# A change to a kernel

A Trainium2 kernel in Tile for eight cores. Each change is traced through the code before it is run; then its result is given, and at the end why.

## The inputs

From the reference program:

~~~python
D_MODEL = 1024
BATCH = 1
SEQ = 2048
DEPTH = 1
MEM_LEN = 256
SB_HEADS = 4
SB_HEAD_DIM = 128
SB_WIDTH = SB_HEADS * SB_HEAD_DIM
Q_BLOCK = 128
POOL_WINDOWS = (2, 4, 8, 16)
POOL_GROUPS = 4
POOL_GROUP_DIM = 128
POOL_WIDTH = POOL_GROUPS * POOL_GROUP_DIM
LRU_BLOCKS = 8
LRU_BLOCK_DIM = 64
LRU_WIDTH = LRU_BLOCKS * LRU_BLOCK_DIM
CONV_WIDTH = 4
LRU_C = 8.0
XA_HEADS = 4
XA_HEAD_DIM = 128
XA_WIDTH = XA_HEADS * XA_HEAD_DIM
N_BRANCH = 4
BRANCH_WIDTH = 512
DN_ALPHA = (2 * DEPTH) ** 0.25
DN_BETA = (8 * DEPTH) ** -0.25
LN_EPS = 1e-5
SPLIT_SIZES = (SB_WIDTH, SB_WIDTH, SB_WIDTH, SB_WIDTH, POOL_WIDTH, POOL_WIDTH, LRU_WIDTH, LRU_WIDTH, XA_WIDTH, XA_WIDTH, N_BRANCH * D_MODEL)
IN_WIDTH = 10 * 512 + N_BRANCH * D_MODEL
kernel_name = 'hybrid_stickbreak_pool_rglru_memxattn'
~~~

The reference program's inputs, by name, type and shape, before any split over the cores:

~~~text
x: bfloat16 [1, 2048, 1024]
mem: bfloat16 [1, 256, 1024]
w_in: bfloat16 [1, 1024, 9216]
w_pool: bfloat16 [1, 4, 128, 128]
pool_scale: bfloat16 [1, 512]
conv_w: bfloat16 [1, 4, 512]
conv_b: bfloat16 [1, 512]
w_rg: bfloat16 [1, 8, 64, 64]
b_rg: bfloat16 [1, 512]
w_ig: bfloat16 [1, 8, 64, 64]
b_ig: bfloat16 [1, 512]
lru_L: bfloat16 [1, 512]
w_mem_kv: bfloat16 [1, 1024, 1024]
w_branch: bfloat16 [1, 4, 512, 1024]
w_out: bfloat16 [1, 1024, 1024]
ln_g: bfloat16 [1, 1024]
ln_b: bfloat16 [1, 1024]
~~~

## The kernel

This version passes the check below.

~~~python
import math
from contextlib import ExitStack
import ml_dtypes
import numpy as np
import concourse.bass as bass
import concourse.tile as tile
from concourse import mybir
from concourse.replica_groups import (
    PhysicalAddress,
    get_dma_mask_from_physical,
    logical_to_physical_core_id,
)
from concourse.kernels.custom_comms.mesh import (
    tile_mesh_allgather_device,
    tile_mesh_alltoall_device,
)
AF = mybir.ActivationFunctionType
ALU = mybir.AluOpType
AX = mybir.AxisListType
BF = mybir.dt.bfloat16
F32 = mybir.dt.float32
ET = mybir.EngineType
GROUPS = [list(range(8))]
MESH = ("core_a", "core_b", "hbm")
SQ, SK, SV, GSB, UP, GP, UL, GL, QX, GX = range(10)
def input_shard_spec():
    return {"x": (None, MESH, None), "w_mem_kv": (None, None, MESH)}
def zipg(*gens):
    gens = list(gens)
    while gens:
        for q in list(gens):
            try:
                yield next(q)
            except StopIteration:
                gens.remove(q)
def to_rank0(tc, cc, dst, src, store, chunks, before, after):
    for arm in tc.SwitchCoreId([ET.Pool, ET.SP], n=128):
        rank = arm.logical % 8
        base = arm.logical - rank
        to = logical_to_physical_core_id(base)
        masks = {
            r: get_dma_mask_from_physical(logical_to_physical_core_id(base + r), to)
            for r in range(1, 8)
        }
        if rank == 0:
            cc.wait_entry_barrier(synchronizes=[dst])
            for a, b in before:
                store(a, b, True)
        for i, (sem, a, b) in enumerate(chunks):
            if rank == 0:
                cc.wait_inc(
                    sem, sum(m.bit_count() for m in masks.values()), acquire=[dst[:, :, a:b]]
                )
                store(a, b, False)
                if i == 0:
                    for a_, b_ in after:
                        store(a_, b_, True)
            else:
                pa = PhysicalAddress.from_phys(to)
                cc.remote_dma(
                    dst[:, rank, a:b], src[:, a:b],
                    remote_sem=sem, pid=pa.pnc, routing_id=pa.rid,
                    dma_engine_mask=masks[rank],
                )
class Filler:
    def __init__(self, gens):
        self.gens = list(gens)
        self.bal = 0.0
    def run(self, us):
        self.bal += us
        while self.bal > 0 and self.gens:
            try:
                self.bal -= next(self.gens[0])
            except StopIteration:
                self.gens.pop(0)
    def drain(self):
        while self.gens:
            for _ in self.gens[0]:
                pass
            self.gens.pop(0)
def kernel(tc, ins, outs):
    nc = tc.nc
    out_d = outs[0]
    x_d, mem_d, w_in_d = ins["x"][0], ins["mem"][0], ins["w_in"][0]
    scale = 1.0 / math.sqrt(128.0)
    alpha = 2.0 ** 0.25
    yc = 1.0 / (4.0 * alpha)
    eps = 1e-5 / (alpha * alpha)
    with ExitStack() as st:
        cp = st.enter_context(tc.sbuf_pool(name="const", bufs=1))
        wp = st.enter_context(tc.sbuf_pool(name="w", bufs=5))
        pp = st.enter_context(tc.sbuf_pool(name="persist", bufs=1))
        zp = st.enter_context(tc.sbuf_pool(name="zz", bufs=1))
        tp = st.enter_context(tc.sbuf_pool(name="tmp", bufs=2))
        ps = st.enter_context(tc.psum_pool(name="ps", bufs=4))
        psA = st.enter_context(tc.psum_pool(name="psA", bufs=2))
        psO = st.enter_context(tc.psum_pool(name="psO", bufs=2))
        st.enter_context(
            tc.manual_schedule(engines={ET.PE, ET.Activation, ET.DVE, ET.SP})
        )
        g = nc.gpsimd
        v_ = nc.vector
        xA = pp.tile([128, 1024], BF, name="xA")
        xB = pp.tile([128, 1024], BF, name="xB")
        nc.sync.dma_start(out=xA[:], in_=x_d[0:128, :])
        nc.sync.dma_start(out=xB[:], in_=x_d[128:256, :])
        def wsec(i, halves=1):
            t = wp.tile([128, 8, 512], BF, name=f"w{i}", tag="w")
            n = 512 // halves
            for h in range(halves):
                nc.sync.dma_start(
                    out=t[:, :, h * n : h * n + n],
                    in_=w_in_d[:, i * 512 + h * n : i * 512 + h * n + n].rearrange(
                        "(k p) c -> p k c", p=128
                    ),
                )
            return t
        wk = wsec(SK, 2)
        wv = wp.tile([128, 8, 512], BF, name="wv", tag="w")
        for h in range(2):
            nc.sync.dma_start(
                out=wv[:, h * 4 : h * 4 + 4, :],
                in_=w_in_d[h * 512 : h * 512 + 512, SV * 512 : SV * 512 + 512].rearrange(
                    "(k p) c -> p k c", p=128
                ),
            )
        pv = cp.tile([36, 128], BF, name="pv")
        for i, key in enumerate(("pool_scale", "conv_b", "b_rg", "b_ig", "lru_L")):
            nc.sync.dma_start(
                out=pv[i * 4 : i * 4 + 4, :], in_=ins[key][0].rearrange("(t p) -> t p", p=128)
            )
        nc.sync.dma_start(
            out=pv[20:36, :], in_=ins["conv_w"][0].rearrange("j (t p) -> (j t) p", p=128)
        )
        wq = wsec(SQ, 2)
        wl = wsec(UL)
        wpool = cp.tile([128, 4, 128], BF, name="wpool")
        wri = cp.tile([128, 2, 4, 128], BF, name="wri")
        mn = tp.tile([128, 2, 1024], BF, name="mn", tag="aa", bufs=1)
        wm = tp.tile([128, 8, 128], BF, name="wm", tag="th1", bufs=1)
        nc.sync.dma_start(out=mn[:], in_=mem_d.rearrange("(b p) c -> p b c", p=128))
        nc.sync.dma_start(
            out=wm[:], in_=ins["w_mem_kv"][0].rearrange("(k p) c -> p k c", p=128)
        )
        wup = wp.tile([128, 8, 512], BF, name="wup", tag="w")
        def load_up(h):
            c_ = UP * 512 + h * 256
            return nc.sync.dma_start(
                out=wup[:, :, h * 256 : h * 256 + 256],
                in_=w_in_d[:, c_ : c_ + 256].rearrange("(k p) c -> p k c", p=128),
            )
        load_up(0)
        ident = cp.tile([128, 128], BF, name="ident")
        ones = cp.tile([128, 128], BF, name="ones")
        zeros = cp.tile([128, 512], BF, name="zeros")
        Um = cp.tile([128, 128], BF, name="Um")
        Uo = cp.tile([128, 128], BF, name="Uo")
        mk = cp.tile([128, 1], F32, name="mk")
        NEGo = cp.tile([128, 64], F32, name="NEGo")
        M0o = tp.tile([128, 64], F32, name="M0o", tag="xt_", bufs=2)
        M1o = tp.tile([128, 64], F32, name="M1o", tag="xt_", bufs=2)
        M0 = cp.tile([128, 64], F32, name="M0")
        M1 = cp.tile([128, 64], F32, name="M1")
        NEG = cp.tile([128, 64], F32, name="NEG")
        oh = cp.tile([128, 8], F32, name="oh")
        npid0 = cp.tile([128, 1], F32, name="npid0")
        spar = cp.tile([128, 1], F32, name="spar")
        epst = cp.tile([128, 1], F32, name="epst")
        v_.memset(zeros[:], 0.0)
        v_.memset(ones[:], 1.0)
        g.affine_select(
            out=ident[:], in_=ones[:], pattern=[[-1, 128]], compare_op=ALU.is_equal,
            fill=0.0, base=0, channel_multiplier=1,
        )
        pid = nc.partition_id()
        g.affine_select(
            out=Um[:], in_=ones[:], pattern=[[-1, 128]], compare_op=ALU.is_ge,
            fill=0.0, base=0, channel_multiplier=1,
        )
        def row127(out, in_, n, fill):
            g.affine_select(
                out=out, in_=in_, pattern=[[0, n]], compare_op=ALU.is_ge,
                fill=fill, base=126, channel_multiplier=-1,
            )
        row127(Uo[:], Um[:], 128, 0.0)
        g.memset(Uo[:, 127:128], 1.0)
        g.memset(Uo[:, 0:1], 0.0)
        g.memset(Uo[0:1, :], 1.0)
        g.affine_select(
            out=mk[:], in_=ones[:, 0:1], pattern=[[0, 1]], compare_op=ALU.is_ge,
            fill=0.0, base=-127, channel_multiplier=1,
        )
        g.affine_select(
            out=M0[:], in_=ones[:, 0:64], pattern=[[1, 64]], compare_op=ALU.is_gt,
            fill=0.0, base=0, channel_multiplier=-1,
        )
        g.affine_select(
            out=M1[:], in_=ones[:, 0:64], pattern=[[1, 64]], compare_op=ALU.is_gt,
            fill=0.0, base=64, channel_multiplier=-1,
        )
        for mo, m in ((M0o, M0), (M1o, M1)):
            row127(mo[:], m[:], 64, 1.0)
            g.memset(mo[0:1, :], 0.0)
        g.memset(M0o[:, 0:1], 0.0)
        g.memset(epst[:], eps)
        g.memset(oh[:], 0.0)
        g.memset(wri[:], 0.0)
        wu_ = ps.tile([128, 512], F32, name="warm", tag="mm")
        for i in range(6):
            nc.tensor.matmul(
                wu_[:], lhsT=zeros[:, 0:128], rhs=zeros[:], start=True, stop=True
            )
        xT = pp.tile([128, 8, 272], BF, name="xT")
        for blk, xt in ((0, xA), (1, xB)):
            for hf in range(2):
                pt = ps.tile([128, 4, 128], BF, name="pt", tag="mm")
                for k in range(4):
                    kk = hf * 4 + k
                    nc.tensor.transpose(
                        pt[:, k, :], xt[:, kk * 128 : (kk + 1) * 128], ident[:]
                    )
                o = xT[:, hf * 4 : hf * 4 + 4, blk * 128 + 16 : blk * 128 + 144]
                if hf == 0:
                    v_.tensor_copy(o, pt[:])
                else:
                    nc.scalar.copy(o, pt[:])
        hs = tp.tile([128, 8, 16], BF, name="hs", tag="pl", bufs=1)
        hr = tp.tile([128, 8, 128], BF, name="hr", tag="qx", bufs=1)
        v_.tensor_copy(hs[:], xT[:, :, 256:272])
        tile_mesh_allgather_device(
            tc, hr[:], hs[:].rearrange("p k c -> p (k c)"), "R p c -> S p R c", replica_groups=GROUPS
        )
        xTs = tp.tile([128, 8, 128], BF, name="xTs", tag="hl", bufs=1)
        v_.tensor_copy(xTs[:], xT[:, :, 144:272])
        v_.tensor_copy(xTs[:, :, 0:1], xT[:, :, 271:272])
        v_.tensor_copy(xTs[:, :, 127:128], xT[:, :, 144:145])
        def xrows(k):
            return xT[:, k, 16:272]
        def mmT(pt, wt, ct, k0=0, k1=8):
            for j in range(2):
                for k in range(8):
                    nc.tensor.matmul(
                        pt[:, j, :], lhsT=wt[:, k, (ct + j) * 128 : (ct + j + 1) * 128],
                        rhs=xrows(k), start=(k == 0), stop=(k == 7),
                    )
                yield 1.05
        def projT(wt, ct):
            pt = ps.tile([128, 2, 256], F32, name="pj", tag="mm")
            for _ in mmT(pt, wt, ct):
                pass
            return pt
        snd = pp.tile([128, 8, 640], BF, name="snd", tag="snd")
        rcv = pp.tile([128, 8, 640], BF, name="rcv")
        sndh = snd[:].rearrange("p (h s) f -> p h s f", s=2)
        for ct in (0, 2):
            pt = projT(wk, ct)
            v_.tensor_copy(sndh[:, ct : ct + 2, 0, 0:256], pt[:])
            nc.scalar.copy(sndh[:, ct : ct + 2, 1, 0:256], pt[:])
            for a, b in ((128, 255), (255, 128)):
                v_.tensor_copy(sndh[:, ct : ct + 2, 0, a : a + 1], pt[:, :, b : b + 1])
                nc.scalar.copy(sndh[:, ct : ct + 2, 1, a : a + 1], pt[:, :, b : b + 1])
        v_.memset(oh[:, bass.ds(pid, 1)], 1.0)
        v_.tensor_scalar(npid0[:], oh[:, 0:1], -1.0, 1.0, ALU.mult, ALU.add)
        v_.tensor_reduce(
            spar[:], oh[:].rearrange("p (a b) -> p b a", b=2)[:, 1:2, :], AX.X, ALU.add
        )
        for neg, m0, m1 in ((NEG, M0, M1), (NEGo, M0o, M1o)):
            v_.tensor_tensor(m1[:], m1[:], m0[:], ALU.subtract)
            v_.scalar_tensor_tensor(neg[:], m1[:], spar[:], m0[:], ALU.mult, ALU.add)
            v_.tensor_scalar(neg[:], neg[:], -1.0, 30000.0, ALU.add, ALU.mult)
        for blk in range(2):
            pt = psA.tile([128, 4, 128], F32, name="pv_", tag="A")
            for k in range(8):
                nc.tensor.matmul(
                    pt[:].rearrange("p h d -> p (h d)"),
                    lhsT=xTs[:, k, :] if blk else xT[:, k, 16:144], rhs=wv[:, k, :],
                    start=(k == 0), stop=(k == 7),
                )
            c_ = slice(256 + blk * 128, 384 + blk * 128)
            v_.tensor_copy(sndh[:, :, 0, c_], pt[:])
            nc.scalar.copy(sndh[:, :, 1, c_], pt[:])
        ptp_ = ps.tile([128, 36], BF, name="ptp_", tag="mm")
        nc.tensor.transpose(ptp_[:], pv[:], ident[0:36, 0:36])
        prm = cp.tile([128, 36], F32, name="prm")
        v_.tensor_copy(prm[:], ptp_[:])
        psc, cb, brg, big, Lv = (prm[:, i * 4 : i * 4 + 4] for i in range(5))
        v_.tensor_scalar_mul(psc, psc, yc)
        cw = prm[:, 20:36].rearrange("p (j t) -> p j t", j=4)
        v_.tensor_scalar_mul(
            xT[:, :, 0:16],
            hr[:, bass.ds((pid + 7) % 8, 1), :].rearrange("p o (k c) -> p (o k) c", k=8),
            npid0[:],
        )
        for ct in (0, 2):
            pt = projT(wq, ct)
            for j in range(2):
                for s in range(2):
                    o = sndh[:, ct + j, s, 512:640].rearrange("p (b c) -> p b c", b=2)
                    i_ = pt[:, j, :].rearrange("p (b s c) -> p b s c", b=2, s=2)[:, :, s, :]
                    if s == 0:
                        q_dve = v_.tensor_scalar_mul(o, i_, scale)
                    else:
                        q_act = nc.scalar.mul(o, i_, scale)
        tile_mesh_alltoall_device(tc, rcv[:], snd[:], replica_groups=GROUPS)
        def after(ld, *first):
            for q_ in first:
                tc.add_manual_dep(
                    ld.ins, q_.ins.name,
                    mybir.DependencyInfo(
                        mybir.DependencyClass.Sync, mybir.DependencyReason.DATA
                    ),
                    reason="keep an exchange ahead of these loads",
                )
        after(load_up(1), q_dve, q_act)
        wqx = wsec(QX)
        for z, key in ((0, "w_rg"), (1, "w_ig")):
            for e in range(2):
                nc.sync.dma_start(
                    out=wri[e * 64 : e * 64 + 64, z, :, e * 64 : e * 64 + 64],
                    in_=ins[key][0].rearrange("(t e) i j -> e i t j", e=2)[e],
                )
        nc.sync.dma_start(out=wpool[:], in_=ins["w_pool"][0].rearrange("g i j -> i g j"))
        hb = cp.tile([128, 2, 4], F32, name="hb")
        v_.tensor_scalar_mul(hb[:, 0, :], brg, 0.5)
        v_.tensor_scalar_mul(hb[:, 1, :], big, 0.5)
        e1 = cp.tile([128, 4], F32, name="e1")
        u1 = cp.tile([128, 4], F32, name="u1")
        d1 = cp.tile([128, 4], F32, name="d1")
        i1 = cp.tile([128, 4], F32, name="i1")
        l1 = cp.tile([128, 4], F32, name="l1")
        c4 = cp.tile([128, 4], F32, name="c4")
        c4n = cp.tile([128, 4], F32, name="c4n")
        v_.tensor_scalar(e1[:], Lv, -1.0, None, ALU.mult)
        v_.tensor_tensor(e1[:], e1[:], Lv, ALU.min)
        nc.scalar.activation(e1[:], e1[:], AF.Exp)
        v_.tensor_scalar_add(u1[:], e1[:], 1.0)
        nc.scalar.activation(l1[:], u1[:], AF.Ln)
        v_.tensor_scalar_add(d1[:], u1[:], -1.0)
        v_.tensor_scalar(i1[:], d1[:], 0.0, None, ALU.is_equal)
        v_.tensor_tensor(l1[:], l1[:], i1[:], ALU.add)
        v_.tensor_tensor(d1[:], d1[:], i1[:], ALU.add)
        v_.reciprocal(d1[:], d1[:])
        v_.tensor_tensor(l1[:], l1[:], d1[:], ALU.mult)
        v_.tensor_tensor(l1[:], l1[:], e1[:], ALU.mult)
        v_.tensor_scalar(u1[:], Lv, -1.0, 0.0, ALU.mult, ALU.max)
        v_.tensor_tensor(l1[:], l1[:], u1[:], ALU.add)
        v_.tensor_scalar_mul(c4[:], l1[:], 4.0)
        v_.tensor_scalar_mul(c4n[:], l1[:], -4.0)
        corr = cp.tile([128, 4, 16], F32, name="corr")
        posf = cp.tile([128, 16], F32, name="posf")
        g.iota(
            posf[:], pattern=[[1, 16]], base=1, channel_multiplier=0,
            allow_small_or_imprecise_dtypes=True,
        )
        for gi in range(4):
            w = float(2 << gi)
            v_.tensor_scalar(corr[:, gi, :], posf[:], w, None, ALU.min)
        v_.reciprocal(corr[:], corr[:])
        for gi in range(4):
            w = float(2 << gi)
            v_.tensor_scalar(corr[:, gi, :], corr[:, gi, :], w, -1.0, ALU.mult, ALU.add)
        v_.tensor_scalar(corr[:], corr[:], oh[:, 0:1], 1.0, ALU.mult, ALU.add)
        ul = tp.tile([128, 4, 272], BF, name="ul", tag="ul", bufs=1)
        memT = tp.tile([128, 8, 256], BF, name="memT", tag="bx", bufs=1)
        def mem_t():
            for b in range(2):
                for hf in range(2):
                    pt = ps.tile([128, 4, 128], BF, name="ptm", tag="mm")
                    for k in range(4):
                        kk = hf * 4 + k
                        nc.tensor.transpose(
                            pt[:, k, :], mn[:, b, kk * 128 : (kk + 1) * 128], ident[:]
                        )
                    nc.scalar.copy(memT[:, hf * 4 : hf * 4 + 4, b * 128 : b * 128 + 128], pt[:])
        for t in range(4):
            if t == 3:
                mem_t()
            pt = ps.tile([128, 272], F32, name="pul", tag="mm")
            for k in range(8):
                nc.tensor.matmul(
                    pt[:], lhsT=wl[:, k, t * 128 : t * 128 + 128], rhs=xT[:, k, :],
                    start=(k == 0), stop=(k == 7),
                )
            nc.scalar.copy(ul[:, t, :], pt[:])
        xc = tp.tile([128, 4, 256], BF, name="xc", tag="xc", bufs=1)
        def conv():
            xf = tp.tile([128, 4, 256], F32, name="xf", tag="aa", bufs=1)
            xm = tp.tile([128, 4, 256], F32, name="xm", tag="mu", bufs=1)
            for t in range(4):
                nc.scalar.activation(
                    xf[:, t, :], ul[:, t, 13:269], AF.Identity,
                    bias=cb[:, t : t + 1], scale=cw[:, 0, t : t + 1],
                )
                yield 0.3
            for j in range(1, 4):
                g.tensor_tensor(
                    xm[:], ul[:, :, 13 + j : 269 + j],
                    cw[:, j, :].unsqueeze(2).to_broadcast([128, 4, 256]), ALU.mult,
                )
                g.tensor_tensor(xc[:] if j == 3 else xf[:], xf[:], xm[:], ALU.add)
                yield 0.01
        y = [None] * 4
        def silu2(wt, t2):
            def mul(ct, th_, v):
                v_.scalar_tensor_tensor(
                    t2[:, ct : ct + 2, :].rearrange("p t c -> p (t c)"), th_[:], 1.0, v,
                    ALU.add, ALU.mult,
                )
            late = None
            for ct in (0, 2):
                pt = ps.tile([128, 2, 256], F32, name="pj", tag="mm")
                for i, us in enumerate(mmT(pt, wt, ct)):
                    yield us
                    if i == 0 and late is not None:
                        mul(*late)
                v = pt[:].rearrange("p j c -> p (j c)")
                th_ = tp.tile([128, 512], BF, name="sth_", tag="sth_", bufs=2)
                nc.scalar.activation(th_[:], v, AF.Tanh, scale=0.5)
                late = (ct, th_, v)
            yield 0.01
            mul(*late)
        def run(gen):
            for _ in gen:
                pass
        sgl = y[2] = pp.tile([128, 4, 256], BF, name="sgl")
        sgp = y[1] = pp.tile([128, 4, 256], BF, name="sgp")
        sgx = y[3] = pp.tile([128, 4, 256], BF, name="sgx")
        sgs = y[0] = pp.tile([128, 4, 256], BF, name="sgs")
        gs = pp.tile([128, 256], BF, name="gs")
        gr = pp.tile([128, 8, 256], BF, name="gr")
        def mem_p():
            pt = ps.tile([128, 256], F32, name="pkv", tag="mm")
            for k in range(8):
                nc.tensor.matmul(
                    pt[:], lhsT=wm[:, k, :], rhs=memT[:, k, :], start=(k == 0), stop=(k == 7)
                )
            yield 1.05
            nc.scalar.copy(gs[:], pt[:])
            tile_mesh_allgather_device(
                tc, gr[:], gs[:], "R p c -> S p R c", replica_groups=GROUPS
            )
        cs = pp.tile([128, 8], F32, name="cs")
        cr = pp.tile([128, 8, 8], F32, name="cr")
        carry = cs[:].rearrange("p (t z) -> p t z", t=4)
        sth = cp.tile([128, 4], F32, name="sth")
        cl = cp.tile([128, 4], F32, name="cl")
        v_.tensor_scalar_mul(cl[:], c4n[:], 256.0)
        L_ = {}
        def lru():
            th = [
                tp.tile([128, 4, 256], BF if z else F32, name=f"th{z}", tag=f"th{z}", bufs=1)
                for z in range(2)
            ]
            for z in range(2):
                for t in range(0, 4, 2):
                    pt = ps.tile([128, 2, 256], F32, name="pri", tag="mm")
                    for j in range(2):
                        nc.tensor.matmul(
                            pt[:, j, :], lhsT=wri[:, z, t + j, :], rhs=xc[:, t + j],
                            start=True, stop=True,
                        )
                    for j in range(2):
                        acc_ = {"accum_out": sth[:, t + j : t + j + 1]} if z == 0 else {}
                        nc.scalar.activation(
                            th[z][:, t + j, :], pt[:, j, :], AF.Tanh,
                            bias=hb[:, z, t + j : t + j + 1], scale=0.5, **acc_,
                        )
                    yield 1.1
            aa = tp.tile([128, 4, 256], F32, name="aa", tag="aa", bufs=1)
            mu = tp.tile([128, 4, 256], F32, name="mu", tag="mu", bufs=1)
            bx = tp.tile([128, 4, 256], F32, name="bx", tag="bx", bufs=1)
            a2 = tp.tile([128, 4, 256], F32, name="a2", tag="a2", bufs=1)
            hl = tp.tile([128, 4, 256], BF, name="hl", tag="hl", bufs=1)
            L_.update(aa=aa, bx=bx, hl=hl)
            for t in range(4):
                nc.scalar.activation(
                    aa[:, t, :], th[0][:, t, :], AF.Exp,
                    bias=c4n[:, t : t + 1], scale=c4n[:, t : t + 1],
                )
                yield 0.4
                g.tensor_tensor(a2[:, t, :], aa[:, t, :], aa[:, t, :], ALU.mult)
                nc.scalar.activation(
                    mu[:, t, :], th[0][:, t, :], AF.Tanh,
                    bias=c4[:, t : t + 1], scale=c4[:, t : t + 1],
                )
                v_.scalar_tensor_tensor(
                    bx[:, t], th[1][:, t], 1.0, xc[:, t], ALU.add, ALU.mult
                )
                yield 0.4
            for t in range(4):
                v_.scalar_tensor_tensor(
                    a2[:, t, :], a2[:, t, :], 1.0, mu[:, t, :], ALU.add, ALU.mult
                )
                yield 0.35
            for t in range(4):
                nc.scalar.activation(
                    carry[:, t, 0:1], sth[:, t : t + 1], AF.Exp,
                    bias=cl[:, t : t + 1], scale=c4n[:, t : t + 1],
                )
            L_["mu"], L_["a2"] = mu, a2
        def lru_scan():
            aa, bx, hl, mu, a2 = (L_[k] for k in ("aa", "bx", "hl", "mu", "a2"))
            nc.scalar.activation(mu[:], a2[:], AF.Sqrt, scale=0.25 * yc * yc)
            yield 1.5
            for t in range(4):
                v_.tensor_tensor(bx[:, t], bx[:, t], mu[:, t], ALU.mult)
                yield 0.35
                v_.tensor_tensor_scan(hl[:, t, :], aa[:, t, :], bx[:, t, :], 0.0, ALU.mult, ALU.add)
                yield 0.58
            v_.tensor_copy(carry[:, :, 1:2], hl[:, :, 255:256])
            tile_mesh_allgather_device(
                tc, cr[:], cs[:], "R p c -> S p R c", replica_groups=GROUPS
            )
            yield 0.4
        pl = tp.tile([128, 4, 256], BF, name="pl", tag="pl", bufs=1)
        pu0 = tp.tile([128, 272], F32, name="pu0", tag="ax0", bufs=1)
        pu1 = tp.tile([128, 3, 272], F32, name="pu1", tag="a2", bufs=1)
        puk = [pu0[:], pu1[:, 0], pu1[:, 1], pu1[:, 2]]
        pwin = [None] * 4
        def pool_u():
            for gi in range(4):
                pt = ps.tile([128, 272], F32, name="pup", tag="mm")
                for k in range(8):
                    nc.tensor.matmul(
                        pt[:], lhsT=wup[:, k, gi * 128 : gi * 128 + 128], rhs=xT[:, k, :],
                        start=(k == 0), stop=(k == 7),
                    )
                yield 1.1
                u = puk[gi]
                nc.scalar.copy(u, pt[:])
                cur, lo = u, 0
                for d in range(gi + 1):
                    sh = 1 << d
                    nx = tp.tile([128, 272], F32, name="pd", tag="xt_", bufs=2)[:]
                    lo2 = lo + sh
                    g.tensor_tensor(
                        nx[:, lo2:272], cur[:, lo2:272], cur[:, lo2 - sh : 272 - sh], ALU.add
                    )
                    cur, lo = nx, lo2
                g.tensor_tensor(cur[:, 16:32], cur[:, 16:32], corr[:, gi, :], ALU.mult)
                g.tensor_scalar_mul(cur[:, 16:272], cur[:, 16:272], 1.0 / (2 << gi))
                g.tensor_tensor(pl[:, gi], cur[:, 16:272], u[:, 16:272], ALU.subtract)
        def pool_mix():
            for gi in range(0, 4, 2):
                pt = ps.tile([128, 2, 256], F32, name="pmx", tag="mm")
                for j in range(2):
                    nc.tensor.matmul(
                        pt[:, j, :], lhsT=wpool[:, gi + j, :], rhs=pl[:, gi + j],
                        start=True, stop=True,
                    )
                yield 0.3
                for j in range(2):
                    v_.scalar_tensor_tensor(
                        sgp[:, gi + j, :], pt[:, j, :], psc[:, gi + j : gi + j + 1],
                        sgp[:, gi + j, :], ALU.mult, ALU.mult,
                    )
        qx = tp.tile([128, 4, 256], BF, name="qx", tag="qx", bufs=1)
        def xa_q():
            for ct in (0, 2):
                pt = ps.tile([128, 2, 256], F32, name="pj", tag="mm")
                yield from mmT(pt, wqx, ct)
                nc.scalar.mul(
                    qx[:, ct : ct + 2, :].rearrange("p t c -> p (t c)"),
                    pt[:].rearrange("p j c -> p (j c)"), scale,
                )
        vm = tp.tile([128, 4, 2, 128], BF, name="vm", tag="ul", bufs=1)
        pT = tp.tile([128, 4, 2, 256], BF, name="pT", tag="pT", bufs=1)
        nmx = cp.tile([128, 2, 4], F32, name="nmx")
        sme = cp.tile([128, 2, 4], F32, name="sme")
        rme = cp.tile([128, 2, 4], F32, name="rme")
        prs = []
        def xa_v():
            for h in range(0, 4, 2):
                pt = ps.tile([128, 2, 2, 128], BF, name="ptv", tag="mm")
                for j in range(2):
                    for b in range(2):
                        nc.tensor.transpose(
                            pt[:, j, b, :], gr[:, 4 + h + j, b * 128 : b * 128 + 128], ident[:]
                        )
                v_.tensor_copy(vm[:, h : h + 2], pt[:])
                yield 0.3
        def xa_s(b):
            pr = tp.tile([128, 4, 256], BF, name="pr", tag="pr", bufs=2)
            prs.append(pr)
            for h in range(0, 4, 2):
                pt = ps.tile([128, 2, 256], F32, name="psc_", tag="mm")
                for j in range(2):
                    nc.tensor.matmul(
                        pt[:, j, :], lhsT=qx[:, h + j, b * 128 : b * 128 + 128],
                        rhs=gr[:, h + j, 0:256], start=True, stop=True,
                    )
                v_.tensor_reduce(
                    nmx[:, b, h : h + 2], pt[:], AX.X, ALU.max, negate=True
                )
                yield 0.3
                for j in range(2):
                    nc.scalar.activation(
                        pr[:, h + j, :], pt[:, j, :], AF.Exp,
                        bias=nmx[:, b, h + j : h + j + 1],
                        accum_out=sme[:, b, h + j : h + j + 1],
                    )
        def xa_n():
            for b in range(2):
                pr = prs[b]
                v_.reciprocal(rme[:, b, :], sme[:, b, :])
                g.tensor_tensor(
                    pr[:], pr[:], rme[:, b, :].unsqueeze(2).to_broadcast([128, 4, 256]), ALU.mult
                )
                yield 0.01
        def xa_t():
            for b in range(2):
                pr = prs[b]
                for h in range(0, 4, 2):
                    pt = ps.tile([128, 2, 2, 128], BF, name="ptp", tag="mm")
                    for j in range(2):
                        for m in range(2):
                            nc.tensor.transpose(
                                pt[:, j, m, :], pr[:, h + j, m * 128 : m * 128 + 128], ident[:]
                            )
                    v_.tensor_copy(pT[:, h : h + 2, :, b * 128 : b * 128 + 128], pt[:])
                    yield 0.3
        def xa_o():
            for h in range(0, 4, 2):
                pt = ps.tile([128, 2, 256], F32, name="pox", tag="mm")
                for j in range(2):
                    for m in range(2):
                        nc.tensor.matmul(
                            pt[:, j, :], lhsT=vm[:, h + j, m, :], rhs=pT[:, h + j, m, :],
                            start=(m == 0), stop=(m == 1),
                        )
                v_.scalar_tensor_tensor(
                    sgx[:, h : h + 2, :], pt[:], yc, sgx[:, h : h + 2, :], ALU.mult, ALU.mult
                )
                yield 0.6
        def lru_fix():
            side.drain()
            H = cp.tile([128, 4, 9], F32, name="H")
            v_.memset(H[:], 0.0)
            aa, bx, hl = L_["aa"], L_["bx"], L_["hl"]
            cg = cr[:].rearrange("p r (t z) -> p z t r", t=4)
            cgc = cp.tile([128, 2, 4, 8], F32, name="cgc")
            for z in range(2):
                L_["got"] = v_.tensor_copy(cgc[:, z], cg[:, z])
            for t in range(4):
                v_.tensor_tensor_scan(
                    H[:, t, 1:9], cgc[:, 0, t, :], cgc[:, 1, t, :], 0.0, ALU.mult, ALU.add
                )
            Hs = cp.tile([128, 4, 8], F32, name="Hs")
            v_.tensor_tensor(
                Hs[:], H[:, :, 0:8], oh[:].unsqueeze(1).to_broadcast([128, 4, 8]), ALU.mult
            )
            ini = cp.tile([128, 4], F32, name="ini")
            v_.tensor_reduce(ini[:], Hs[:], AX.X, ALU.add)
            yield 0.01
            for t in range(4):
                v_.tensor_tensor_scan(
                    hl[:, t, :], aa[:, t, :], bx[:, t, :], ini[:, t : t + 1], ALU.mult, ALU.add
                )
                yield 0.6
            g.tensor_tensor(sgl[:], hl[:], sgl[:], ALU.mult)
        tgp = [pp.tile([128, 2, 8, 256], BF, name=f"tg{n}", tag="snd" if n == 0 else "tg") for n in range(2)]
        tg = [tgp[n // 2][:, n % 2] for n in range(4)]
        acc = pp.tile([128, 8, 256], F32, name="acc")
        def gate(n, hfs=(0, 1)):
            for hf in hfs:
                wt = wsec(10 + n * 2 + hf)
                for ct in (0, 2):
                    pt = ps.tile([128, 2, 256], F32, name="pj", tag="mm")
                    yield from mmT(pt, wt, ct)
                    c = hf * 4 + ct
                    nc.scalar.activation(
                        tg[n][:, c : c + 2, :].rearrange("p t c -> p (t c)"),
                        pt[:].rearrange("p j c -> p (j c)"), AF.Tanh, scale=0.5,
                    )
        def wbr(n):
            t = wp.tile([128, 4, 1024], BF, name=f"wb{n}", tag="w")
            nc.sync.dma_start(
                out=t[:], in_=ins["w_branch"][0, n].rearrange("(k p) c -> p k c", p=128)
            )
            return t
        def branch(n):
            wb = wbr(n)
            for c in range(0, 8, 2):
                pt = ps.tile([128, 2, 256], F32, name="pbr", tag="mm")
                for j in range(2):
                    for k in range(4):
                        nc.tensor.matmul(
                            pt[:, j, :], lhsT=wb[:, k, (c + j) * 128 : (c + j + 1) * 128],
                            rhs=y[n][:, k, :], start=(k == 0), stop=(k == 3),
                        )
                    yield 0.53
                v_.scalar_tensor_tensor(
                    acc[:, c : c + 2, :], tg[n][:, c : c + 2, :], 1.0, pt[:], ALU.add, ALU.mult
                )
        def silu_sec(sec, t2):
            wt = wsec(sec)
            yield from silu2(wt, t2)
        zs, sps = {}, {}
        def geom(grp, n):
            lo = max(0, (n - grp + 1) // 2)
            return lo, lo * 64, (n - grp) >= 0 and (n - grp) % 2 == 0
        zall = [zp.tile([128, 4096 + 512 * i], F32, name=f"zall{i}", tag=f"z{i}") for i in range(2)]
        spall = [zp.tile([128, 4096 + 512 * i], BF, name=f"spall{i}", tag=f"sp{i}") for i in range(2)]
        yrcv = pp.tile([128, 8, 128], BF, name="yrcv")
        def y_sb():
            for s_ in range(2):
                o = sgs[:].rearrange("p h (b s c) -> p h b s c", b=2, s=2)[:, :, :, s_, :]
                v_.scalar_tensor_tensor(
                    o, yrcv[:].rearrange("p (h s) (b c) -> p h s b c", s=2, b=2)[:, :, s_], yc,
                    o, ALU.mult, ALU.mult,
                )
            yield 0.6
        sched = []
        for n in range(15, -1, -1):
            sched.append((1, n))
            if n > 0:
                sched.append((0, n - 1))
        zoff = [0, 0]
        run(mem_p())
        fill1 = Filler([pool_u(), xa_q()])
        for i, (grp, n) in enumerate(sched):
            lo, f, diag = geom(grp, n)
            pool, tag = ((ps, "mm"), (psA, "A"), (psO, "O"))[i % 3]
            pt = pool.tile([128, 512], F32, name="pz", tag=tag)
            nc.tensor.matmul(
                pt[:, f:512], lhsT=rcv[:, n // 2, (n % 2) * 128 : (n % 2) * 128 + 128],
                rhs=rcv[:, lo:8, 512 + grp * 64 : 576 + grp * 64], start=True, stop=True,
            )
            zo = zoff[grp]
            zoff[grp] += 512 - f
            z = zall[grp][:, zo : zo + 512 - f]
            sp = spall[grp][:, zo : zo + 512 - f]
            d = 64 if diag else 0
            if diag:
                v_.tensor_tensor(
                    z[:, 0:64], pt[:, f : f + 64], (NEGo if n % 2 else NEG)[:], ALU.add
                )
            if f + d < 512:
                v_.tensor_copy(z[:, d:], pt[:, f + d : 512])
            nc.scalar.activation(sp, z, AF.Softplus)
            zs[grp, n], sps[grp, n] = z, sp
            fill1.run(0.15 + 0.3 * (8 - lo) / 8)
        fill1.drain()
        wo = []
        def load_wo():
            for i in range(2):
                t = zp.tile([128, 4, 1024], BF, name=f"wo{i}", tag=f"sp{i}")
                ld = nc.sync.dma_start(
                    out=t[:],
                    in_=ins["w_out"][0, i * 512 : i * 512 + 512].rearrange("(k p) c -> p k c", p=128),
                )
                if i == 0:
                    after(ld, L_["got"])
                wo.append(t)
        fill2 = Filler(
            [
                silu_sec(GX, sgx), gate(1, (0,)), zipg(gate(1, (1,)), xa_s(0)),
                zipg(gate(3, (0,)), xa_s(1)), zipg(gate(3, (1,)), xa_v(), xa_n()),
                zipg(silu_sec(GL, sgl), xa_t()), zipg(gate(0, (0,)), xa_o()), gate(0, (1,)),
                silu_sec(GP, sgp), silu_sec(GSB, sgs),
                zipg(gate(2, (0,)), pool_mix(), y_sb()), zipg(gate(2, (1,)), lru_fix()), branch(1),
            ]
        )
        side = Filler([conv()])
        As, Os, pend = [], [], [None, None]
        for grp in range(2):
            A = psA.tile([128, 512], F32, name="A", tag="A")
            O = psO.tile([128, 512], F32, name="O", tag="O")
            As.append(A)
            Os.append(O)
        def acc_mm(out, f, first, stop, lhsT, rhs):
            nc.tensor.matmul(
                out[:, f:512], lhsT=lhsT, rhs=rhs, start=first, stop=stop, skip_group_check=True
            )
        def pv_mm(grp, n, w, f, first):
            acc_mm(
                Os[grp], f, first, n == 0,
                rcv[:, n // 2, 256 + (n % 2) * 128 : 384 + (n % 2) * 128], w[:, f:512],
            )
        fill2.run(2.0)
        ysnd = tp.tile([128, 8, 128], BF, name="ysnd", tag="qx", bufs=1)
        for i, (grp, n) in enumerate(sched):
            lo, f, diag = geom(grp, n)
            z, sp = zs[grp, n], sps[grp, n]
            A = As[grp]
            acc_mm(A, f, True, True, (Uo if n % 2 else Um)[:], sp)
            if n > 0:
                nsp = sps[grp, n - 1][:, f - geom(grp, n - 1)[1] :]
                if n % 2 == 0:
                    v_.tensor_tensor(nsp[0:1], nsp[0:1], A[0:1, f:512], ALU.add)
                else:
                    v_.scalar_tensor_tensor(
                        nsp[96:128], A[96:128, f:512], mk[96:128], nsp[96:128], ALU.mult, ALU.add
                    )
            v_.tensor_tensor(z, z, A[:, f:512], ALU.subtract)
            w = tp.tile([128, 512], BF, name="wexp", tag="wexp", bufs=4)
            nc.scalar.activation(w[:, f:512], z, AF.Exp)
            if pend[grp] is not None:
                pv_mm(grp, *pend[grp])
            pend[grp] = (n, w, f, pend[grp] is None)
            fill2.run(0.9 + 0.5 * (8 - lo) / 8 + (0.6 if n <= 1 else 0.0))
            if i == 16:
                side = Filler([lru()])
            if i >= 16:
                side.run(0.6)
            elif i >= 2:
                side.run(0.3)
            if n == 0:
                pv_mm(grp, *pend[grp])
                v_.tensor_copy(
                    ysnd[:, :, grp * 64 : grp * 64 + 64],
                    Os[grp][:].rearrange("p (r c) -> p r c", r=8),
                )
        tile_mesh_alltoall_device(tc, yrcv[:], ysnd[:], replica_groups=GROUPS)
        side.drain()
        fr = [zp.tile([128, 8, 1024], BF, name=f"fr{i}", tag=f"z{i}") for i in range(2)]
        side = Filler([lru_scan()])
        while fill2.gens:
            fill2.run(1.0)
            side.run(0.9)
        accb = tp.tile([128, 8, 256], BF, name="accb", tag="aa", bufs=1)
        wb = {n: wbr(n) for n in (3, 2, 0)}
        load_wo()
        lg = tp.tile([128, 1024], BF, name="lg", tag="xc", bufs=1)
        lb = tp.tile([128, 1024], BF, name="lb", tag="th1", bufs=1)
        nc.sync.dma_start(out=lg[:], in_=ins["ln_g"][0].partition_broadcast(128))
        nc.sync.dma_start(out=lb[:], in_=ins["ln_b"][0].partition_broadcast(128))
        dmy = cp.tile([128, 1], F32, name="dmy")
        nc.scalar.activation(dmy[:], epst[:], AF.Sqrt)
        mT = tp.tile([128, 8, 256], BF, name="mT", tag="bx", bufs=1)
        def br_rows(wb, yy, blk, c):
            b_ = slice(blk * 128, blk * 128 + 128)
            pt = ps.tile([128, 4, 128], F32, name="pb0", tag="mm")
            for j in range(4):
                for k in range(4):
                    nc.tensor.matmul(
                        pt[:, j, :], lhsT=wb[:, k, (c + j) * 128 : (c + j + 1) * 128],
                        rhs=yy[:, k, b_], start=(k == 0), stop=(k == 3),
                    )
            return pt
        def br(n, blk, c, eng, tag="pr"):
            b_ = slice(blk * 128, blk * 128 + 128)
            pt = br_rows(wb[n], y[n], blk, c)
            m = tp.tile([128, 4, 128], F32, name="mg2", tag=tag, bufs=2 if tag == "pr" else 1)
            v_.scalar_tensor_tensor(
                m[:], tg[n][:, c : c + 4, b_], 1.0, pt[:], ALU.add, ALU.mult
            )
            dst = accb if n == 2 else acc
            eng.tensor_tensor(dst[:, c : c + 4, b_], acc[:, c : c + 4, b_], m[:], ALU.add)
        def br0(blk, c):
            b_ = slice(blk * 128, blk * 128 + 128)
            pt = br_rows(wb[0], sgs, blk, c)
            m = tp.tile([128, 4, 128], BF, name="mg0", tag="pr", bufs=2)
            def evac():
                v_.scalar_tensor_tensor(
                    m[:], tg[0][:, c : c + 4, b_], 1.0, pt[:], ALU.add, ALU.mult
                )
                v_.tensor_tensor(mT[:, c : c + 4, b_], m[:], accb[:, c : c + 4, b_], ALU.add)
            return evac
        out_v = out_d[0].rearrange("(r b p) c -> b p r c", b=2, p=128)
        S_ = [{}, {}]
        cols = [
            [(0, 512, psO, "O"), (512, 1024, psO, "O")],
            [(0, 512, psA, "A"), (512, 768, psA, "A"), (768, 1024, ps, "mm")],
        ]
        def out_x(blk):
            q = S_[blk]
            q["stt"] = cp.tile([128, 4, 6], F32, name=f"bst{blk}")
            q["pt"] = []
            xt = xB if blk else xA
            for a, b, pool, tag in cols[blk]:
                pt = pool.tile([128, 512], F32, name="po", tag=tag)
                q["pt"].append(pt)
                nc.tensor.matmul(
                    pt[:, 0 : b - a], lhsT=ident[:], rhs=xt[:, a:b], start=True, stop=False,
                    skip_group_check=True,
                )
        def out_part(blk, i):
            q = S_[blk]
            a, b, _, _ = cols[blk][i]
            pt = q["pt"][i]
            for k in range(8):
                nc.tensor.matmul(
                    pt[:, 0 : b - a], lhsT=mT[:, k, blk * 128 : blk * 128 + 128],
                    rhs=wo[k // 4][:, k % 4, a:b],
                    start=False, stop=(k == 7), skip_group_check=True,
                )
            for e in range(a, b, 256):
                v_.bn_stats(q["stt"][:, e // 256, :], pt[:, e - a : e - a + 256])
        def norm_stats(blk, mid=None):
            q = S_[blk]
            mv = cp.tile([128, 2], F32, name=f"mv{blk}")
            rs = cp.tile([128, 1], F32, name=f"rs{blk}")
            nm = cp.tile([128, 1], F32, name=f"nm{blk}")
            v_.bn_aggr(mv[:], q["stt"][:].rearrange("p a b -> p (a b)"))
            nc.scalar.activation(rs[:], mv[:, 1:2], AF.Sqrt, bias=epst[:])
            if blk:
                cen = tp.tile([128, 256], F32, name="cen", tag="mu", bufs=1)
                v_.scalar_tensor_tensor(
                    cen[:], q["pt"][2][:, 0:256], mv[:, 0:1], lg[:, 768:1024],
                    ALU.subtract, ALU.mult,
                )
            else:
                mid()
            v_.reciprocal(rs[:], rs[:])
            q["fin"] = tp.tile([128, 1024], BF, name="fin", tag="pl" if blk else "qx", bufs=1)
            if blk:
                c_ = slice(768, 1024)
                v_.scalar_tensor_tensor(
                    q["fin"][:, c_], cen[:], rs[:], lb[:, c_], ALU.mult, ALU.add
                )
            v_.tensor_scalar(nm[:], mv[:, 0:1], rs[:], -1.0, ALU.mult, ALU.mult)
            q["t"] = []
            for (a, b, _, _), pt in list(zip(cols[blk], q["pt"]))[:2]:
                t = tp.tile([128, 512], BF, name="nrm", tag="wexp", bufs=4)
                nc.scalar.activation(
                    t[:, 0 : b - a], pt[:, 0 : b - a], AF.Identity, bias=nm[:], scale=rs[:]
                )
                q["t"].append((t[:, 0 : b - a], slice(a, b)))
        def affine(blk, i):
            q = S_[blk]
            t, c_ = q["t"][i]
            v_.tensor_tensor(t, t, lg[:, c_], ALU.mult)
            v_.tensor_tensor(q["fin"][:, c_], t, lb[:, c_], ALU.add)
        def send(blk, quarters, before, after):
            fin = S_[blk]["fin"]
            def store(a, b, own):
                nc.sync.dma_start(
                    out=out_v[blk][:, 0:1, a:b] if own else out_v[blk][:, 1:8, a:b],
                    in_=fin[:, a:b].unsqueeze(1) if own else fr[blk][:, 1:8, a:b],
                )
            to_rank0(
                tc, cc, fr[blk][:], fin[:], store,
                [(cc.sems[4 * blk + i], i * 256, i * 256 + 256) for i in quarters], before, after,
            )
        with tc.collective(
            replica_groups=GROUPS, shared_outs=[fr[0][:], fr[1][:]], sems=8,
            alternate_barrier_sems=True,
        ) as cc:
            br(3, 0, 0, g)
            br(3, 0, 4, v_)
            br(2, 0, 0, g)
            br(2, 0, 4, v_)
            br0(0, 0)()
            br0(0, 4)()
            br(3, 1, 0, g, "a2")
            out_x(0)
            out_part(0, 0)
            out_part(0, 1)
            norm_stats(0, lambda: br(3, 1, 4, g, "th0"))
            br(2, 1, 0, g, "a2")
            affine(0, 0)
            br(2, 1, 4, g, "th0")
            late = [br0(1, 0), br0(1, 4)]
            out_x(1)
            for evac in late:
                evac()
            affine(0, 1)
            send(0, (0, 1, 2, 3), [(0, 512)], [(512, 1024)])
            for i in range(3):
                out_part(1, i)
            norm_stats(1)
            affine(1, 0)
            affine(1, 1)
            send(1, (3, 0, 1, 2), [(768, 1024), (0, 512)], [(512, 768)])
~~~

## The check

Each version is built for the chip and then run in the instruction-level simulator with its race detector on. The run must end, and the outputs must be finite and agree with the reference within bounds. A version can fail by a data race, a semaphore race, a deadlock, NaN or inf, wrong values, a read of memory that it has not written, or a refusal by the build. The simulator fills memory that was never written with NaN and refuses most reads of bytes that still belong to an earlier tile. Tile gives a tile its slot at its first write; tiles of one tag take their slots in the order in which the code first writes them, while other ready work may be reordered; a deadlock over slots is found when the kernel is built.

## Change 1, to the kernel above

~~~diff
--- before.py
+++ after.py
@@ -491,6 +491,9 @@
                 v_.scalar_tensor_tensor(
                     a2[:, t, :], a2[:, t, :], 1.0, mu[:, t, :], ALU.add, ALU.mult
                 )
+                g.tensor_scalar(
+                    mu[:, t, :], a2[:, t, :], 0.25 * yc * yc, 0.5, ALU.mult, ALU.pow
+                )
                 yield 0.35
             for t in range(4):
                 nc.scalar.activation(
@@ -500,8 +503,6 @@
             L_["mu"], L_["a2"] = mu, a2
         def lru_scan():
             aa, bx, hl, mu, a2 = (L_[k] for k in ("aa", "bx", "hl", "mu", "a2"))
-            nc.scalar.activation(mu[:], a2[:], AF.Sqrt, scale=0.25 * yc * yc)
-            yield 1.5
             for t in range(4):
                 v_.tensor_tensor(bx[:, t], bx[:, t], mu[:, t], ALU.mult)
                 yield 0.35
~~~

### Trace

1. Hunk 1, in `lru`: after each DVE `a2` update, a Pool `g.tensor_scalar` reads `a2[:, t, :]` and writes `mu[:, t, :]`, both F32 [128, 256] SBUF slices (tags "a2", "mu"), using `ALU.mult` then `ALU.pow`. Hunk 2, in `lru_scan`: the whole-tile ACT `Sqrt` from `a2` to `mu` and its `yield 1.5` go. No tile, tag, PSUM bank or explicit semaphore is added.

2. Is the arithmetic the same? The removed line gave sqrt(0.25·yc²·a2). The new line gives (a2·0.25·yc²)^0.5, because op0 is `mult` with the first scalar and op1 is `pow` with 0.5. Trips t = 0, 1, 2, 3 cover `[128, 4, 256]` exactly. The values match apart from the rounding of the two functions.

3. Can the base of the power be negative, giving NaN? `a2` is (aa·aa + 1)·mu, with mu = tanh(c4·th + c4). `c4` is 4·`l1`, and `l1` becomes log1p(exp(-|L|)) plus max(-L, 0), which is nonnegative. `th[0]` is a tanh, so it is at least -1; rounding c4·th cannot take its magnitude above c4, so the sum is at least zero. The base is nonnegative. At zero, pow with 0.5 gives 0, with no division afterwards.

4. Is the operand legal for Pool? Both `mu` and `a2` come from `tp`, an SBUF pool; the Trainium skill's GPSIMD page forbids PSUM to this engine, and none is touched. Scalars are immediates, the dtype is F32 on both sides, and partitions are 0 to 127. Whether this engine implements `ALU.pow` is not stated by the Trainium skill; `g.tensor_scalar_mul(cur[:, 16:272], ...)` shows only the related multiply form on Pool. This remains a residual build risk, with no printed refusal.

5. Does the write to `mu[:, t]` overrun its reader? For t = 0, ACT writes `mu[:, 0]` with Tanh, DVE reads it in `v_.scalar_tensor_tensor(a2[:, t, :], a2[:, t, :], 1.0, mu[:, t, :], ...)`, then Pool overwrites it. Pool's read of `a2[:, 0]` is a RAW on that DVE instruction and its write a WAR on the same one. Tile tracks both and emits the waits; `manual_schedule` names PE, Activation, DVE and SP for ordering and replaces no dependency. Trips 1, 2 and 3 repeat this on disjoint 1024-byte slices.

6. Is the earlier Pool write of `a2` ordered? `g.tensor_tensor(a2[:, t, :], aa..., aa...)` precedes the DVE update, which precedes the pow. Cross-core staleness on Pool concerns partitions written by another Q7 core; here every partition reads its own data, and the DVE instruction stands between anyway.

7. Who reads the result? `v_.tensor_tensor(bx[:, t], bx[:, t], mu[:, t], ALU.mult)` in `lru_scan`. `L_["mu"]` is set at the end of `lru`, and `side.drain()` runs before `side = Filler([lru_scan()])`, so all four writes are traced before the first read. The tile names are unchanged.

8. Do the timings of the generators break anything? `lru` keeps yields of 4·1.1 + 8·0.4 + 4·0.35 = 9.0. `i` = 16 to 30 gives 15·0.6 = 9.0, and any rounding remainder falls to `side.drain()`. `lru_scan` now yields 4·(0.35 + 0.58) + 0.4 = 4.12 instead of 5.62, so its allgather may be traced sooner. It still follows the `yrcv` alltoall, and `lru_fix` opens with `side.drain()`, so `cr` has its writer before `cgc` reads it.

9. Could Pool and DVE wait in a circle? Each pow waits only for its preceding DVE update; DVE waits for it only at the later `bx` multiply. If a pow is traced after the alltoall through the drain, that exchange depends on `ysnd`, whose DVE copies precede the `bx` multiplies. No backward edge forms.

10. Slots: `cen` later takes "mu", and `mg2` takes "a2" in `br(3, 1, 0, g, "a2")`. The old tiles' last readers are now DVE for `mu` and Pool for `a2`, both before those first writes, so the releases precede reuse.

11. ACT tables: does something depend on the removed Sqrt having loaded its set? The build places a load before each activation needing one, and the later `dmy` Sqrt remains. Closed.

12. No race, cycle or bad value follows. The riskiest access is the Pool overwrite of `mu[:, t]`, closed by its RAW on the DVE-written `a2[:, t, :]`. The remaining doubt is builder support for `pow` on Pool. The forecast is a pass.

Verdict before the run: it passes the check (chance of passing: 84 in 100).

### Result

The version was refused by the build.

~~~text
AssertionError: tensor_scalar on nc.gpsimd: op0=mult and op1=pow must each be one of bypass, add, subtract, mult, max, min, is_equal, is_gt, is_ge, is_le, is_lt, the Pool engine's TENSOR_SCALAR op set (neuron-cc: NCC_IXCG966 "Instruction engine check failed (Pool)"; a bit-vector op pair is a Vector-engine-only form there, NCC_IBIR766). not_equal and the bit-vector ops run on nc.vector.tensor_scalar; divide, pow, mod and abs_max on neither engine's tensor_scalar
~~~

## Why change 1 failed

Another version passed the same check. Against the failing version:

~~~diff
--- before.py
+++ after.py
@@ -203,6 +203,8 @@
             g.memset(mo[0:1, :], 0.0)
         g.memset(M0o[:, 0:1], 0.0)
         g.memset(epst[:], eps)
+        half = cp.tile([128, 1], F32, name="half")
+        g.memset(half[:], 0.5)
         g.memset(oh[:], 0.0)
         g.memset(wri[:], 0.0)
         wu_ = ps.tile([128, 512], F32, name="warm", tag="mm")
@@ -491,8 +493,8 @@
                 v_.scalar_tensor_tensor(
                     a2[:, t, :], a2[:, t, :], 1.0, mu[:, t, :], ALU.add, ALU.mult
                 )
-                g.tensor_scalar(
-                    mu[:, t, :], a2[:, t, :], 0.25 * yc * yc, 0.5, ALU.mult, ALU.pow
+                g.tensor_tensor(
+                    mu[:, t, :], a2[:, t, :], half[:].to_broadcast([128, 256]), ALU.pow
                 )
                 yield 0.35
             for t in range(4):
@@ -504,7 +506,7 @@
         def lru_scan():
             aa, bx, hl, mu, a2 = (L_[k] for k in ("aa", "bx", "hl", "mu", "a2"))
             for t in range(4):
-                v_.tensor_tensor(bx[:, t], bx[:, t], mu[:, t], ALU.mult)
+                v_.scalar_tensor_tensor(bx[:, t], bx[:, t], 0.5 * yc, mu[:, t], ALU.mult, ALU.mult)
                 yield 0.35
                 v_.tensor_tensor_scan(hl[:, t, :], aa[:, t, :], bx[:, t, :], 0.0, ALU.mult, ALU.add)
                 yield 0.58
~~~

The added line `g.tensor_scalar(mu[:, t, :], a2[:, t, :], 0.25 * yc * yc, 0.5, ALU.mult, ALU.pow)` asks the Pool engine for a `tensor_scalar` whose second operation is a power. The message states the deciding rule: on `nc.gpsimd` both operations must come from a fixed list, bypass to is_lt. `mult` is on it and `pow` is not. It adds that `pow` runs on neither engine's `tensor_scalar`. The builder therefore asserts when `lru` first reaches this call at t = 0; data, slots and ordering play no part.

The repair replaces the form. A constant `half` of 0.5 is written by `g.memset(half[:], 0.5)`, and `g.tensor_tensor(mu[:, t, :], a2[:, t, :], half[:].to_broadcast([128, 256]), ALU.pow)` raises by a tensor exponent; that version passed, so the check accepts this form on Pool. The dropped factor moves to `lru_scan`: `bx` is now multiplied by `0.5 * yc` and by `mu`. Since sqrt(0.25·yc²·a2) equals 0.5·yc·sqrt(a2) for positive yc, the product is unchanged but for rounding. The repair removes the refused instruction form itself, so it is a cure of the refusal and does not merely silence it.

On a chip. The build refuses this version, so no program exists and nothing reaches a chip.

The trace in hindsight. Step 4 stood on the deciding place and left it open. It noted that `ALU.pow` on this engine "is not stated by the Trainium skill", compared it with `g.tensor_scalar_mul(cur[:, 16:272], ...)`, and then called it a residual risk "with no printed refusal". A multiply is no evidence for a power, and absence of a rule was treated as nearly harmless; step 12 then forecast a pass. The printed kernel gave a warning: every Pool `tensor_tensor` and `tensor_scalar_mul` call in it adds, subtracts or multiplies, and `pow` occurs nowhere in it, on any engine. That raises doubt without proving the refusal, whose exact list comes from the message.

Step 8's count is right but its use is loose: `lru` yields 4·1.1 + 8·0.4 + 4·0.35 = 9.0, as stated, but `Filler` charges only returned yields and the last block after the yields runs on a further call, so equality with 15·0.6 does not show that it ends in the loop. The later `side.drain()`, which step 8 names for a rounding remainder, covers that block too.

To carry over. When a change moves an operation to Pool's `tensor_scalar`, check each of op0 and op1 against that instruction's own permitted set; `pow` is outside it, though the Pool `tensor_tensor` form with `pow` passed the check here.
